# Two-layer sequence model mixing gated linear attention, softmax attention and LRU branches

A Trainium2 kernel in raw Bass, and a series of changes to it. Each change is traced through the code, then its result is given.

The kernel runs two layers over 512 tokens, with every weight unit streamed by `sync` DMAs into a ring of `RAW` = 7 slots. ACT copies each unit into one of `HI` = 3 `whi` buffers, the DVE forms the remainder in `wlo`, and the PE multiplies into two PSUM bank pairs that ACT and the DVE empty in `edge`. Between those units the engines interleave gated linear attention, softmax attention and a bidirectional LRU, which use PSUM banks 4 to 7 and shared SBUF buffers such as `l_tr`, `l_ti`, `l_a` and `l_th`. Engines are ordered only by named semaphores whose counts grow across heads, blocks and layers, while `Chain.link` makes an engine wait for its own instruction before using its result.

## The inputs

The reference program's inputs, by name, type and shape:

~~~text
x: float32 [1, 256, 1024]
c: float32 [1, 1024]
ctx: float32 [1, 256, 1024]
c_ctx: float32 [1024]
w_ada: float32 [2, 1024, 6144]
b_ada: float32 [2, 6144]
norm_gains: float32 [2, 4, 1024]
w_in: float32 [2, 1024, 9760]
gla_w_decay: float32 [2, 2, 16, 512]
gla_b_decay: float32 [2, 2, 512]
gla_norm_g: float32 [2, 1024]
att_q_norm_g: float32 [2, 128]
att_k_norm_g: float32 [2, 128]
lru_conv_w: float32 [2, 4, 1024]
lru_conv_b: float32 [2, 1024]
lru_w_gates: float32 [2, 2, 2, 8, 128, 128]
lru_b_gates: float32 [2, 2, 2, 1024]
lru_lambda: float32 [2, 2, 1024]
w_branch: float32 [2, 3, 1024, 1024]
w_out: float32 [2, 1024, 1024]
ffn_w_up: float32 [2, 1024, 5632]
ffn_conv_w: float32 [2, 3, 5632]
ffn_conv_b: float32 [2, 5632]
ffn_w_down: float32 [2, 2816, 1024]
~~~

## The kernel

This version passes the check below. Parts that the changes do not touch are left out, as marked.

~~~python
from contextlib import ExitStack
import numpy as np
import concourse.bass as bass
from concourse import mybir
F32 = mybir.dt.float32
F32R = mybir.dt.float32r
I32 = mybir.dt.int32
ALU = mybir.AluOpType
ACT = mybir.ActivationFunctionType
AX_X = mybir.AxisListType.X
P = 128
D_MODEL, SEQ, CTX, DEPTH, GRID_W = 1024, 256, 256, 2, 64
TOK = CTX + SEQ
KT = D_MODEL // P
EPS = 1e-6
HEADS, DK, DV, RANK, TEMP, CHUNK = 4, 128, 256, 16, 16.0, 64
NCH = TOK // CHUNK
AQ, AKV, HD = 8, 2, 128
BLOCKS = 8
D_FF = 2816
FT = D_FF // P
UK, UC = 4, 256
RAW, HI, LEAD = 7, 3, 2
PCOLS = {}
# ... lines 25 to 29 left out
NPAR = _at
CONSTS, READY = 20, 5
LN_EXP = "natural_log_exp_and_others"
DOWN_UNITS = -(-FT // UK)
DOWN_LAST = FT - UK * (DOWN_UNITS - 1)
LRP = 32
AK, AC = 2, 512
ADA_SUM = KT // AK
ADA_CHUNKS = DEPTH * 6 * D_MODEL // AC
ADA_UNITS = 6 * D_MODEL // AC * ADA_SUM
def UNITS_OF(name):
    return DOWN_UNITS if name == "down" else 2
PAIR_ORDER = ([("gqk", 0), ("gqk", 1), ("gv", 0), ("gqk", 2), ("gv", 1), ("gqk", 3), ("gv", 2), ("akv", 0), ("gv", 3),
# ... lines 43 to 47 left out
UNIT, PAIR_UNIT, PAIR_AT = [], [], {}
# ... lines 49 to 53 left out
NU = len(UNIT)
PAIR_UNIT.append(NU)
def first_unit(l, name, i=0):
    return PAIR_UNIT[PAIR_AT[l, name, i]]
ADA_CHUNK = [0, 2, 1, 3] + list(range(4, ADA_CHUNKS))
ADA_PAIRS = [("y", 0), ("y", 2), ("g2", 0), ("g2", 1), ("g2", 2), ("g2", 3), ("out", 0), ("out", 2)] \
    + [("up", i) for i in range(0, FT, 2)] + [("down", 0)]
ADA_RUN = {first_unit(0, n, i): 4 + k for k, (n, i) in enumerate(ADA_PAIRS)}
assert len(ADA_RUN) == ADA_CHUNKS - 4
RING, RING_W, RING_A = [], {}, {}
# ... lines 64 to 71 left out
LRU_PAIRS = 20
LRU_AT = [0, 2, 5, 7, 10, 12, 15, 17]
class Chain:
    def __init__(self, eng, sem):
        self.eng, self.sem, self.k = eng, sem, 0
    def link(self, ins):
        ins.then_inc(self.sem, 1)
        self.k += 1
        self.eng.wait_ge(self.sem, self.k)
def build(nc, xt, cvec, weights, w_ada, w_gate, w_lr, w_dec, params, rope, out):
    with ExitStack() as ctx:
        def sb(name, shape, dt=F32):
            return ctx.enter_context(nc.sbuf_tensor(name, shape, dt))
        def sem(name):
            return ctx.enter_context(nc.semaphore(name))
# ... lines 87 to 109 left out
        SLOT = 4 * TOK
        base = -(-nc.sbuf_base // 64) * 64
        slots = (nc.sbuf_usable_end - base) // SLOT
        ctx.enter_context(nc.sbuf_tensor("arena", [P, slots * TOK], F32, align_bytes=64))
        def at(name, slot, shape, dt=F32, extra=0):
            size = 4 * int(np.prod(shape[1:]))
            assert slot * SLOT + extra + size <= slots * SLOT, (name, slot, size, slots)
            return nc.alloc_sbuf_tensor_at(name, shape, dt, offset=base + slot * SLOT + extra)
        def tiles(name, slot, n, dt=F32):
            return at(name, slot, [P, n, TOK], dt)
        X, H, WR, WH, M = 0, 8, 24, 24 + 2 * RAW, 24 + 2 * RAW + 2 * HI
# ... lines 121 to 163 left out
        ps = ctx.enter_context(nc.psum_tensor("ps", [P, 8, 512], F32))
        PAIR = [ps[:, 0:2], ps[:, 2:4]]
        KEEP = keep[:].bitcast(I32)
        MOD = [mod[:, l] for l in range(DEPTH)]
# ... lines 168 to 182 left out
        s_lrw, s_wdec = sem("lr_weights_loaded"), sem("decay_weights_loaded")
        s_lrz, s_lrh, s_lrl = sem("lr_pad_zeroed"), sem("lr_hi_made"), sem("lr_lo_made")
        s_lrp, s_lr, s_amz = sem("lr_done"), sem("lr_copied"), sem("att_mask_zeroed")
        s_gz, s_ga, s_gl, s_gm = sem("decay_logits_done"), sem("abs_made"), sem("ln_made"), sem("min_made")
        s_gc, s_ge, s_go, s_qd = sem("cum_made"), sem("decay_exps_made"), sem("decayed_k_made"), sem("decayed_q_made")
        s_keT, s_keTc, s_att, s_attm = sem("keT_done"), sem("keT_copied"), sem("gla_att_done"), sem("gla_att_masked")
        s_kv, s_state, s_o = sem("kv_done"), sem("states_made"), sem("gla_o_done")
        s_ostat, s_oT, s_orstd, s_on = sem("o_rows_scaled"), sem("o_transposed"), sem("o_rstd"), sem("o_normed")
        s_prod, s_mix, s_evh, s_b = sem("product_made"), sem("mixed_made"), sem("split_hi_made"), sem("split_pairs_made")
        s_eva, s_fs = sem("centre_made"), sem("ffn_silu")
        s_asq, s_asd, s_aln = sem("att_squares"), sem("att_stat_done"), sem("att_ln_made")
        s_arstd, s_anorm, s_arot, s_arope = sem("att_rstd"), sem("att_normed"), sem("att_swapped"), sem("att_roped")
        s_sc, s_nb, s_ex = sem("scores_done"), sem("neg_max_made"), sem("probs_exped")
        s_pn, s_pt, s_ptc, s_av = sem("probs_normed"), sem("probs_transposed"), sem("probsT_copied"), sem("att_out_done")
        s_ahi, s_alo = sem("att_hi"), sem("att_lo")
        s_lz, s_ltz, s_lt, s_la2 = sem("lru_logits_done"), sem("lru_logits_taken"), sem("lru_exps_made"), sem("lru_squares")
        s_lv, s_ls, s_lh = sem("lru_v_made"), sem("lru_sqrt_made"), sem("lru_h_made")
        s_c_act, s_c_dve = sem("act_chain"), sem("dve_chain")
        s_out = sem("out_stored")
        block = ctx.enter_context(nc.Block())
        def pcol(l, name):
            a, b = PCOLS[name]
            return par[:, l, a:b]
        def c0_of(l):
            return 0 if l < DEPTH - 1 else CTX
        def segs_of(c0):
            return [s for s in range(2) if (s + 1) * CTX > c0]
        def prod_count(l, name, i):
            return 30 * l + {"r": 0, "y": 4, "up": 8}[name] + i + 1
        def split_count(l, name, i):
            return 34 * l + {"r": 0, "y": 4, "b2": 8, "up": 12}[name] + i + 1
        def mix_count(l, name, i):
            return 8 * l + {"b0": 0, "b2": 4}[name] + i + 1
        def centre_count(l, name, i):
            return (4 + FT) * l + {"lx": 0, "up": 4}[name] + i + 1
        def wait_pair_taken(eng, l, name, i):
            q = PAIR_AT[l, name, i]
            eng.wait_ge(taken[q % 2], q // 2 + 1)
        def wait_pair_used(eng, q):
            eng.wait_ge(s_used, PAIR_UNIT[q + 1])
        CHUNK_ORDER = [list(range(NCH)), [3, 2, 1, 0, 7, 6, 5, 4]]
        HSCALE = HD ** -0.5
        A_TILES = AQ + AKV
        def att_tile(t):
            return ak[:, t] if t < AKV else aq[:, t - AKV]
        def att_from(l, t):
            return 0 if t < AKV else c0_of(l)
        def att_items(l):
            ng = len(segs_of(c0_of(l)))
            return (0 if l == 0 else 16), [(h, g) for h in range(AQ) for g in range(2 - ng, 2)]
        @block.sync
        def _(sp_):
            sp_.dma_start(x[:], xt).then_inc(s_in, 16)
            for k in range(4):
                for r in (0, 2):
                    sp_.dma_start(ada_first[k][:, r], w_ada[ADA_SUM * ADA_CHUNK[k] + r]).then_inc(ada_full[k], 16)
            for n, (kind, v, r) in enumerate(RING):
                s = n % RAW
                if n >= RAW:
                    prev, pv, pr = RING[n - RAW]
                    if prev == "w":
                        sp_.wait_ge(s_used, pv + 1)
                    else:
                        sp_.wait_ge(s_round, 2 * pv + pr // 2 + 1)
                if kind == "w":
                    sp_.dma_start(wraw[s][:], weights[v]).then_inc(raw_full[s], 16)
                else:
                    sp_.dma_start(wada[s][:], w_ada[ADA_SUM * ADA_CHUNK[v] + r]).then_inc(raw_full[s], 16)
            sp_.wait_ge(s_x, KT * 2 * DEPTH)
            sp_.dma_start(out, x[:, :, CTX:TOK]).then_inc(s_out, 16)
            sp_.wait_ge(s_out, 16)
        def wait_raw(eng, n):
            eng.wait_ge(raw_full[n % RAW], 16 * (n // RAW + 1))
        @block.gpsimd
        def _(pool):
            pool.dma_start(par[:], params).then_inc(s_par, 16)
            pool.dma_start(cin[:], cvec).then_inc(s_par, 16)
            pool.dma_start(cs[:], rope).then_inc(s_par, 16)
            nc.gpsimd.memset(ident[:], 0.0).then_inc(s_const, 1)
            nc.gpsimd.memset(swap[:], 0.0).then_inc(s_const, 1)
            nc.gpsimd.memset(keep[:], 1.0).then_inc(s_const, 1)
            made = 3
            def select(v, op, fill, base, pattern, mult):
                nonlocal made
                pool.wait_ge(s_const, made)
                nc.gpsimd.affine_select(out=v, in_=v, compare_op=op, fill=fill, base=base, pattern=pattern,
                                        channel_multiplier=mult).then_inc(s_const, 1)
                made += 1
            select(ident[:], ALU.not_equal, 1.0, 0, [[-1, P]], 1)
            for off, fill in ((32, -1.0), (-32, 1.0)):
                for axis in range(2):
                    m0 = 64 * axis + (0 if off > 0 else 32)
                    select(swap[:, m0:m0 + 32], ALU.not_equal, fill, -(m0 + off), [[-1, 32]], 1)
            for d, sign in enumerate((1, -1)):
                for c in range(P // CHUNK):
                    v = keep[:, d, c * CHUNK:(c + 1) * CHUNK]
                    select(v, ALU.is_ge, 0.0, -c * CHUNK, [[0, CHUNK]], 1)
                    select(v, ALU.is_ge, 0.0, (c + 1) * CHUNK - 1, [[0, CHUNK]], -1)
                    select(v, ALU.is_ge, 0.0, sign * c * CHUNK, [[sign, CHUNK]], -sign)
            assert made == CONSTS
            for l in range(DEPTH):
                if l:
                    pool.wait_ge(s_gz, HEADS * l)
                for d in range(2):
                    pool.dma_start(wdec[d * LRP:d * LRP + RANK, :], w_dec[l, d]).then_inc(s_wdec, 16)
                if l:
                    pool.wait_ge(s_b, split_count(l - 1, "up", FT - 1))
                pool.dma_start(lrw[:], w_lr[l]).then_inc(s_lrw, 16)
                pool.wait_ge(s_on, HEADS * (l + 1))
                if l:
                    pool.wait_ge(s_red, ADA_CHUNKS)
                pool.dma_start(wgate[:], w_gate[BLOCKS * l]).then_inc(s_gate, 16)
                for n in range(BLOCKS):
                    b = BLOCKS * l + n
                    if n < BLOCKS - 1:
                        pool.wait_ge(s_lz, 2 * b + 2)
                        pool.dma_start(wgate[:], w_gate[b + 1]).then_inc(s_gate, 16)
                    pool.wait_ge(s_lt, b + 1)
                    nc.gpsimd.tensor_tensor(l_tr[:], l_a[:], l_a[:], ALU.mult).then_inc(s_la2, 1)
        @block.scalar
        def _(act):
            chain = Chain(act, s_c_act)
            link = chain.link
            A_ = nc.scalar.activation
            def hi(u):
                wait_raw(act, RING_W[u])
                if u >= HI:
                    act.wait_ge(s_used, u - HI + 1)
                A_(whi[u % HI][:], wraw[RING_W[u] % RAW][:], ACT.Copy).then_inc(s_hi, 1)
            def ev_free(l, name, i):
                if i:
                    if name == "g1":
                        wait_pair_taken(act, l, "b1", i - 1)
                    elif name in ("g0", "g2"):
# ... lines 317 to 327 left out
            def evac_first(q):
# ... lines 329 to 354 left out
                elif name in ("g0", "g1", "g2"):
                    ev_free(l, name, i)
                    A_(ev[:, :, c0:], pair_[:, :, c0:], ACT.Tanh, scale=0.5).then_inc(done, 1)
                elif name == "out":
                    A_(sqm[:, 2 * i:2 * i + 2, c0:], pair_[:, :, c0:], ACT.Square).then_inc(s_sq, 1)
# ... lines 360 to 372 left out
            def evac_second(q):
# ... lines 374 to 381 left out
                elif name == "b2":
                    act.wait_ge(s_mix, mix_count(l, "b2", i))
                    A_(mh[:, two, c0:], mixed[:, two, c0:], ACT.Copy, scale=0.5).then_inc(s_evh, 1)
                elif name == "up":
                    j = i % 2
# ... lines 387 to 390 left out
            def edge(u):
                q = UNIT[u][4] - 1 if u < NU and UNIT[u][3] == 0 else len(PAIR_UNIT) - 2 if u == NU else -1
                if q >= 0:
                    evac_first(q)
                if u + LEAD < NU:
                    hi(u + LEAD)
                if q >= 0:
                    evac_second(q)
            def rstd_made(n, c0):
                act.wait_ge(s_stat, n + 1)
                link(A_(rstd[:, c0:], ps[:, 6, c0:], ACT.Ln, scale=1.0 / D_MODEL, bias=eps[:]))
                A_(rstd[:, c0:], rstd[:, c0:], ACT.Exp, scale=-0.5).then_inc(s_rstd, 1)
            def squares_of_x(dst, ready, c0):
                for j in range(4):
                    act.wait_ge(s_x, ready + 2 * j + 2) if ready >= 0 else None
                    A_(dst[:, 2 * j:2 * j + 2, c0:], x[:, 2 * j:2 * j + 2, c0:], ACT.Square).then_inc(s_sq, 1)
            def make_h(l, n, shift, segs, src):
                for k in range(KT):
                    act.wait_ge(s_nt, KT * n + k + 1)
                    for s in segs:
                        c = slice(s * CTX, (s + 1) * CTX)
                        ins = A_(hh[:, k, c], src[:, k, c], ACT.Identity, bias=MOD[l][:, 8 * shift + k, s:s + 1])
                    ins.then_inc(s_hhi, 1)
# ... lines 414 to 420 left out
            for l in range(DEPTH):
# ... lines 422 to 431 left out
                link(A_(sp[:, 0], sp[:, 0], ACT.Ln, bias=one[:]))
                A_(sp[:, 1], pcol(l, "lam"), ACT.Relu, scale=-1.0).then_inc(s_sp, 1)
                rstd_made(4 * l, 0)
                act.wait_ge(s_lrw, 16 * (l + 1))
# ... lines 436 to 444 left out
                def decay_logs(h):
# ... lines 446 to 451 left out
                    link(A_(gl_ke[:], gl_ke[:], ACT.Exp, scale=-1.0))
                    A_(gl_ke[:], gl_ke[:], ACT.Ln, bias=one[:]).then_inc(s_gl, 1)
                def decay_exps(h):
                    n = h + HEADS * l
                    act.wait_ge(s_gc, n + 1)
                    A_(gl_ke[:], gl_ke[:], ACT.Exp, scale=1.0 / TEMP).then_inc(s_ge, 1)
                    A_(gl_ki[:], gl_c[:], ACT.Exp, scale=-1.0 / TEMP).then_inc(s_ge, 1)
                    A_(gl_ep[:], gl_c[:], ACT.Exp, scale=1.0 / TEMP).then_inc(s_ge, 1)
                def keT_copy(h):
                    act.wait_ge(s_keT, h + HEADS * l + 1)
                    A_(keT[:].rearrange("p d t k -> p d (t k)"), ps[:, 6:8], ACT.Copy).then_inc(s_keTc, 1)
                t_first = c0 // P
                def out_squares(h):
# ... lines 465 to 469 left out
                    link(A_(gstat[:, 1, t_first:], gstat[:, 0, t_first:], ACT.Ln, scale=1.0 / DV, bias=eps[:]))
                    A_(gstat[:, 1, t_first:], gstat[:, 1, t_first:], ACT.Exp, scale=-0.5).then_inc(s_orstd, 1)
                if l == 0:
                    edge(u0)
# ... lines 474 to 494 left out
                def tile_square(t):
# ... lines 496 to 498 left out
                    else:
                        wait_pair_taken(act, l, "akv", 0)
                    act.wait_ge(s_asd, n - 1) if n > 1 else None
                    A_(asq[n % 2][:, 0, att_from(l, t):], att_tile(t)[:, att_from(l, t):], ACT.Square).then_inc(s_asq, 1)
                def tile_rstd(t, bank):
                    n, c = A_TILES * l + t, att_from(l, t)
                    act.wait_ge(s_asd, n + 1)
                    act.wait_ge(s_anorm, n - 1) if n > 1 else None
                    A_(astat[n % 2][:, 0, c:], ps[:, bank, c:], ACT.Ln, scale=1.0 / HD, bias=eps[:]).then_inc(s_aln, 1)
                    act.wait_ge(s_aln, n + 1)
                    A_(astat[n % 2][:, 0, c:], astat[n % 2][:, 0, c:], ACT.Exp, scale=-0.5).then_inc(s_arstd, 1)
                n0, items = att_items(l)
                def exps(k):
                    g, b = items[k][1], k % 2
                    act.wait_ge(s_nb, n0 + k + 1)
                    for t in range(2):
                        ins = A_(prob[b][:, t, 0:(g + 1) * CTX], ps[:, 4 + t, 0:(g + 1) * CTX], ACT.Exp,
                                 scale=HSCALE, bias=nb[:, b, t:t + 1], accum_out=sums[:, b, t:t + 1])
                    ins.then_inc(s_ex, 1)
                def probT_copy(k):
                    g, b = items[k][1], k % 2
                    act.wait_ge(s_pt, n0 + k + 1)
                    A_(probT[b][:, 0:2 * g + 2], ps[:, 6:8].rearrange("p a (b c) -> p (a b) c", c=SEQ)[:, 0:2 * g + 2],
                       ACT.Copy).then_inc(s_ptc, 1)
                def out_hi(k):
                    h, g = items[k]
                    act.wait_ge(s_av, n0 + k + 1)
                    A_(bh[:, h, g * CTX:(g + 1) * CTX], ps[:, 6, 0:SEQ], ACT.Copy).then_inc(s_ahi, 1)
# ... lines 527 to 536 left out
                for h in range(AQ):
                    even, v = h % 2 == 0, ub + 9 * h // 6 + h % 2
                    first = (2 if l == 0 else 1) * h
                    for k in ((first, first + 1) if l == 0 else (first,)):
                        probT_copy(k)
                        if k + 1 < len(items):
                            exps(k + 1)
                        if k == first:
                            if even:
                                edge(v)
                            if h + 2 < AQ:
                                tile_square(AKV + h + 2)
                        out_hi(k)
                        if k == first:
                            if not even:
                                edge(v)
                            if h + 2 < AQ:
                                tile_rstd(AKV + h + 2, 7)
                        if k != first or l:
                            if even:
                                edge(v + 1)
                act.wait_ge(s_c4, l + 1)
                def lru_tanhs(n):
                    b = BLOCKS * l + n
                    act.wait_ge(s_lh, b) if b else None
                    for d in range(2):
                        act.wait_ge(s_lz, 2 * b + d + 1)
                        for g, buf in enumerate((l_tr, l_ti)):
                            t = 4 * n + 2 * d + g
                            ins = A_(buf[:, d], ps[:, 4 + 2 * d + g], ACT.Tanh, scale=0.5, bias=hbias[:, t:t + 1])
                        ins.then_inc(s_ltz, 1)
                def lru_exps(n):
                    b = BLOCKS * l + n
                    act.wait_ge(s_ltz, 2 * b + 2)
                    for d in range(2):
                        k4 = sp[:, 2, 2 * n + d:2 * n + d + 1]
                        A_(l_a[:, d], l_tr[:, d], ACT.Exp, scale=k4, bias=k4)
                        ins = A_(l_th[:, d], l_tr[:, d], ACT.Tanh, scale=k4, bias=k4)
                    ins.then_inc(s_lt, 1)
                def lru_sqrt(n):
                    act.wait_ge(s_lv, BLOCKS * l + n + 1)
                    A_(l_tr[:], l_tr[:], ACT.Sqrt, scale=-0.25).then_inc(s_ls, 1)
                u3 = first_unit(l, "g1")
                for a in range(LRU_PAIRS):
                    edge(u3 + 2 * a)
                    if a - 1 in LRU_AT:
                        lru_tanhs(LRU_AT.index(a - 1))
                    if a - 2 in LRU_AT:
                        lru_sqrt(LRU_AT.index(a - 2))
                    edge(u3 + 2 * a + 1)
                    if a - 1 in LRU_AT:
                        lru_exps(LRU_AT.index(a - 1))
                for u in range(first_unit(l, "y"), first_unit(l, "up") + 1):
                    edge(u)
                act.preload_act_table_set(LN_EXP)
                rstd_made(4 * l + 1, c0)
                squares_of_x(sqm, KT * 2 * l, c0)
# ... lines 594 to 601 left out
        def _(dve):
            chain = Chain(dve, s_c_dve)
            link = chain.link
            V = nc.vector
            def lo(u):
                dve.wait_ge(s_hi, u + 1)
                s = RING_W[u] % RAW
                V.tensor_tensor(wlo[s][:], wraw[s][:], whi[u % HI][:].bitcast(F32), ALU.subtract).then_inc(s_lo, 1)
            def copy_rows(k):
                dve.wait_ge(s_round, 2 * k + 2)
                dve.wait_ge(s_red, k) if k else None
                V.tensor_copy(ada_rows[:], ps[:, k if k < 4 else 5, :]).then_inc(s_rowc, 1)
            def take_mod(k):
                dve.wait_ge(s_red, k + 1)
                layer, t = divmod(4 * ADA_CHUNK[k], 6 * KT)
                V.tensor_tensor(mod[:, layer, t:t + 4, :], ps[:, 4, 0:8].rearrange("p (t s) -> p t s", s=2),
                                pcol(layer, "b_ada")[:, t:t + 4, None].broadcast_to([P, 4, 2]), ALU.add).then_inc(s_ada, 1)
            def gains(l, n, k0=0, k1=KT):
                m, plus = ((1, 1.0), (2, 0.0), (4, 1.0), (5, 0.0))[n]
                link(V.scalar_tensor_tensor(gmod[:, n, k0:k1], MOD[l][:, 8 * m + k0:8 * m + k1], plus,
                                            pcol(l, "gains")[:, 8 * n + k0:8 * n + k1, None].broadcast_to([P, k1 - k0, 2]),
                                            ALU.add, ALU.mult))
            def shifted(dst, src, sh, k, name, l, tile, c):
                def seg(v):
                    return v.rearrange("p (s t) -> p s t", t=CTX)[:, c // CTX:]
                o, v = seg(dst), seg(src)
                a, b = (slice(-sh, CTX), slice(0, CTX + sh)) if sh < 0 else (slice(0, CTX - sh), slice(sh, CTX))
                return V.scalar_tensor_tensor(o[:, :, a], v[:, :, b], pcol(l, name)[:, tile:tile + 1], o[:, :, a],
                                              ALU.mult, ALU.add)
            def evac_first(q):
# ... lines 632 to 645 left out
                elif name == "y":
                    wait_pair_taken(dve, l, "y", i)
                    dve.wait_ge(s_lh, BLOCKS * l + 2 * i + 2)
                    V.tensor_tensor(xc[:, two, c0:], ev[:, :, c0:], xc[:, two, c0:], ALU.mult).then_inc(s_prod, 1)
                elif name in ("b0", "b1", "b2"):
                    wait_pair_used(dve, q)
                    wait_pair_taken(dve, l, "g" + name[1], i)
                    dst = mixed[:, two, c0:] if name == "b1" else ev[:, :, c0:]
                    V.scalar_tensor_tensor(dst, ev[:, :, c0:], 1.0, pair_[:, :, c0:], ALU.add, ALU.mult).then_inc(done, 1)
                    if name != "b1":
                        wait_pair_taken(dve, l, name, i)
                        V.tensor_tensor(mixed[:, two, c0:], mixed[:, two, c0:], ev[:, :, c0:], ALU.add).then_inc(s_mix, 1)
                elif name == "up":
                    j = i % 2
# ... lines 660 to 685 left out
            def edge(u):
                q = UNIT[u][4] - 1 if u < NU and UNIT[u][3] == 0 else len(PAIR_UNIT) - 2 if u == NU else -1
                if u + LEAD - 4 in ADA_RUN:
                    copy_rows(ADA_RUN[u + LEAD - 4])
                if q >= 0:
                    evac_first(q)
                if u + LEAD < NU:
                    lo(u + LEAD)
                if u + LEAD - 6 in ADA_RUN:
                    take_mod(ADA_RUN[u + LEAD - 6])
                if q >= 0:
                    evac_second(q)
# ... lines 698 to 712 left out
            def residual(n, src, gain, segs):
                dve.wait_ge(s_rstd, n + 1)
                for k in range(KT):
# ... lines 716 to 720 left out
                    c = slice(segs[0] * CTX, TOK)
                    V.tensor_tensor(x[:, k, c], x[:, k, c], src[:, k, c], ALU.add).then_inc(s_x, 1)
            V.memset(ones[:], 1.0).then_inc(s_ready, 1)
            V.memset(one[:], 1.0).then_inc(s_ready, 1)
            V.memset(eps[:], EPS).then_inc(s_ready, 1)
            V.memset(csil32[:], 0.0).then_inc(s_ready, 1)
            link(V.memset(scanmask[:], 1.0))
            link(V.memset(scanmask[:, :, 0:1], 0.0))
            dve.wait_ge(s_const, CONSTS)
            V.tensor_reduce(pick[:], ident[:].rearrange("p (j c) -> p c j", c=32)[:, 0:2], AX_X, ALU.add).then_inc(s_ready, 1)
            dve.wait_ge(s_csil, 1)
            dve.wait_ge(s_ready, READY)
            V.tensor_copy(csil32[:, :, 0:2], csil[:]).then_inc(s_c32, 1)
            dve.wait_ge(s_par, 48)
            dve.wait_ge(s_in, 16)
            for l in range(DEPTH):
                c0, segs = c0_of(l), segs_of(c0_of(l))
                W = TOK - c0
                u0 = first_unit(l, "gqk")
                if l:
                    edge(u0)
                    residual(4 * l - 1, y2, 3, segs_of(c0_of(l - 1)))
                    dve.wait_ge(s_ada, ADA_CHUNKS)
                    for n in range(4):
                        gains(l, n)
                link(V.tensor_scalar(hbias[:], pcol(l, "b_gate"), 0.5, None, ALU.mult))
                dve.wait_ge(s_sp, l + 1)
                link(V.tensor_tensor(sp[:, 0], sp[:, 0], sp[:, 1], ALU.add))
                V.tensor_scalar(sp[:, 2], sp[:, 0], -4.0, None, ALU.mult).then_inc(s_c4, 1)
                V.memset(lrh[:].bitcast(F32), 0.0).then_inc(s_lrz, 1)
                V.memset(lrl[:].bitcast(F32), 0.0).then_inc(s_lrz, 1)
                dve.wait_ge(s_lrh, l + 1)
                lrh_, lrl_ = (v[:, :, 0:2 * LRP].rearrange("p k (d c) -> p k d c", c=LRP)[:, :, :, 0:RANK]
                              for v in (lrh, lrl))
                V.tensor_tensor(lrl_, lrw[:], lrh_.bitcast(F32), ALU.subtract).then_inc(s_lrl, 1)
                if l == 0:
                    for u in range(LEAD):
                        lo(u)
                    for half in range(2):
                        for k in (2 * half, 2 * half + 1):
                            copy_rows(k)
                            take_mod(k)
                        dve.wait_ge(s_ada, 2 * half + 2)
                        gains(0, 0, 4 * half, 4 * half + 4)
# ... lines 765 to 772 left out
                def chunks(v):
                    return v.rearrange("p (n c) -> p n c", c=CHUNK)
# ... lines 775 to 802 left out
                def decayed_q(h):
                    n = h + HEADS * l
                    dve.wait_ge(s_o, n) if n else None
                    dve.wait_ge(s_ge, n * 3 + 3)
                    q = gqk[:, h, 0:1, c0:].broadcast_to([P, 2, W])
                    V.scalar_tensor_tensor(gl_qd[:, :, c0:], q, DK ** -0.5, gl_ep[:, :, c0:], ALU.mult, ALU.mult)\
                        .then_inc(s_qd, 1)
# ... lines 810 to 821 left out
                def states(h, e):
                    n = h + HEADS * l
                    dve.wait_ge(s_kv, n * 4 + e + 1)
                    dve.wait_ge(s_state, n * 4 + e) if e else None
                    last = min(2 * e + 1, NCH - 2)
                    for p in range(2 * e, last + 1):
# ... lines 828 to 839 left out
                def scale_rows(h):
                    dve.wait_ge(s_orstd, h + HEADS * l + 1)
                    for t in range(t_first, TOK // P):
                        ins = V.tensor_scalar(go[:, t], ps[:, 4 + t // 2, DV * (t % 2):DV * (t % 2 + 1)],
                                              gstat[:, 1, t:t + 1], None, ALU.mult)
                    ins.then_inc(s_ostat, 1)
                def norm_out(h):
                    dve.wait_ge(s_oT, h + HEADS * l + 1)
                    for v in range(2):
                        ins = V.tensor_scalar(gqk[:, h, v, c0:], ps[:, 6 + v, c0:],
                                              pcol(l, "g_gla")[:, h * 2 + v:h * 2 + v + 1], None, ALU.mult)
                    ins.then_inc(s_on, 1)
                if l == 0:
                    edge(u0)
# ... lines 854 to 893 left out
                def tile_rope(t, bank):
                    n, v = A_TILES * l + t, att_tile(t)[:, CTX:]
                    dve.wait_ge(s_anorm, n + 1)
                    V.tensor_tensor(arot[n % 2][:, 1], v, cs[:, 0], ALU.mult)
                    dve.wait_ge(s_arot, n + 1)
                    link(V.tensor_tensor(arot[n % 2][:, 0], ps[:, bank, 0:SEQ], cs[:, 1], ALU.mult))
                    V.tensor_tensor(v, arot[n % 2][:, 0], arot[n % 2][:, 1], ALU.add).then_inc(s_arope, 1)
                n0, items = att_items(l)
                def row_max(k):
                    g, b = items[k][1], k % 2
                    dve.wait_ge(s_sc, n0 + k + 1)
                    link(V.tensor_reduce(mx[:, b], ps[:, 4:6, 0:(g + 1) * CTX], AX_X, ALU.max))
                    V.tensor_scalar(nb[:, b], mx[:, b], -HSCALE, None, ALU.mult).then_inc(s_nb, 1)
                def normalise(k):
                    g, b = items[k][1], k % 2
                    dve.wait_ge(s_ex, n0 + k + 1)
                    link(V.reciprocal(rsum[:, b], sums[:, b]))
                    for t in range(2):
                        v = prob[b][:, t, 0:(g + 1) * CTX]
                        ins = V.tensor_scalar(v, v, rsum[:, b, t:t + 1], None, ALU.mult)
                    ins.then_inc(s_pn, 1)
                def out_lo(k):
                    h, g = items[k]
                    c = slice(g * CTX, (g + 1) * CTX)
                    dve.wait_ge(s_ahi, n0 + k + 1)
                    V.tensor_tensor(bl[:, h, c], ps[:, 6, 0:SEQ], bh[:, h, c].bitcast(F32), ALU.subtract).then_inc(s_alo, 1)
                ua = first_unit(l, "aq", 1)
                edge(ua)
                norm_out(HEADS - 1)
                for t in range(4):
                    tile_norm(t)
                for t in range(4):
                    tile_rope(t, 4 + t)
                edge(ua + 1)
                row_max(0)
                normalise(0)
                ub = ua + 2
                for h in range(AQ):
                    even, v = h % 2 == 0, ub + 9 * h // 6 + h % 2
                    first = (2 if l == 0 else 1) * h
                    for k in ((first, first + 1) if l == 0 else (first,)):
                        if k + 1 < len(items):
                            row_max(k + 1)
                        if k == first and even:
                            edge(v)
                        if k + 1 < len(items):
                            normalise(k + 1)
                        out_lo(k)
                        if k == first:
                            if not even:
                                edge(v)
                            if h + 2 < AQ:
                                tile_norm(AKV + h + 2)
                        if k != first or l:
                            if even:
                                edge(v + 1)
                            if h + 2 < AQ:
                                tile_rope(AKV + h + 2, 7)
                def lru_v(n):
                    b = BLOCKS * l + n
                    dve.wait_ge(s_la2, b + 1)
                    V.scalar_tensor_tensor(l_tr[:], l_tr[:], 1.0, l_th[:], ALU.add, ALU.mult).then_inc(s_lv, 1)
                    link(V.scalar_tensor_tensor(l_ti[:], l_ti[:], 1.0, xc[:, n, None].broadcast_to([P, 2, TOK]),
                                                ALU.add, ALU.mult))
                def lru_h(n):
                    b = BLOCKS * l + n
                    l_h = l_th
                    dve.wait_ge(s_ls, b + 1)
                    link(V.tensor_tensor(l_ti[:], l_ti[:], l_tr[:], ALU.mult))
                    V.tensor_tensor_scan(l_h[:, 0], l_a[:, 0], l_ti[:, 0], 0.0, ALU.mult, ALU.add)
                    link(V.tensor_tensor_scan(l_h[:, 1, 0:CTX][:, ::-1], l_a[:, 1, 0:CTX][:, ::-1],
                                              l_ti[:, 1, 0:CTX][:, ::-1], 0.0, ALU.mult, ALU.add))
                    link(V.tensor_tensor_scan(l_h[:, 1, CTX:][:, ::-1], l_a[:, 1, CTX:][:, ::-1],
                                              l_ti[:, 1, CTX:][:, ::-1], l_h[:, 1, 0:1], ALU.mult, ALU.add))
                    V.tensor_tensor(xc[:, n, c0:], l_h[:, 0, c0:], l_h[:, 1, c0:], ALU.add).then_inc(s_lh, 1)
                u3 = first_unit(l, "g1")
                for a in range(LRU_PAIRS):
                    edge(u3 + 2 * a)
                    if a - 2 in LRU_AT:
                        lru_v(LRU_AT.index(a - 2))
                    edge(u3 + 2 * a + 1)
                    if a - 2 in LRU_AT:
                        lru_h(LRU_AT.index(a - 2))
                for u in range(first_unit(l, "y"), first_unit(l, "up") + 1):
                    edge(u)
                    if l == 0 and u == first_unit(0, "out", 2):
                        dve.wait_ge(s_ada, 10)
                        gains(0, 1)
                        gains(0, 2)
                residual(4 * l + 1, mixed, 1, segs)
                dve.wait_ge(s_rstd, 4 * l + 3)
                split_h(l, 2 * l + 1, 2, 3, segs, nt)
                for u in range(first_unit(l, "up") + 1, first_unit(l, "down", 3) + DOWN_UNITS):
                    edge(u)
                    if l == 0 and u == first_unit(0, "down", 1):
                        dve.wait_ge(s_ada, 12)
                        gains(0, 3)
            residual(4 * DEPTH - 1, y2, 3, segs_of(c0_of(DEPTH - 1)))
        @block.tensor
        def _(pe):
# ... lines 994 to 1003 left out
            def ada_pick(k):
                pe.wait_ge(s_rowc, k + 1)
                pe.wait_ge(s_ada, k) if k else None
                for f in range(AC // P):
                    ins = mm(ps[:, 4, 2 * f:2 * f + 2], ada_rows[:, f * P:(f + 1) * P], pick[:], start=True, stop=True)
                ins.then_inc(s_red, 1)
            def operands(name):
                if name in ("b0", "b1", "b2"):
                    return bh, bl
                return {"out": (mh, ml), "down": (fh, fl)}.get(name, (hh, hl))
            def ready(l, name, i, h):
# ... lines 1015 to 1020 left out
                elif name == "b1":
                    n0, items = att_items(l)
                    pe.wait_ge(s_alo, n0 + len(items) // 2 * (h + 1))
                elif name == "b0":
                    pe.wait_ge(s_b, split_count(l, "r", 2 * h + 1))
# ... lines 1026 to 1071 left out
            def parts(u, a, b):
                for k in range(a, b):
                    part(u + k // 6, k % 6)
            def sum_squares(n, j, src, c0):
                pe.wait_ge(s_sq, 4 * n + j + 1)
                for k in (2 * j, 2 * j + 1):
                    ins = mm(ps[:, 6, c0:], ones[:], src[:, k, c0:], start=k == 0, stop=k == KT - 1)
                if j == 3:
                    ins.then_inc(s_stat, 1)
            pe.wait_ge(s_ready, READY)
            pe.wait_ge(s_const, CONSTS)
            for l in range(DEPTH):
# ... lines 1084 to 1092 left out
                        if k:
                            ada_pick(k - 1)
                    ada_pick(3)
                t_first = c0 // P
                u0 = first_unit(l, "gqk")
                def decays(h):
                    n = h + HEADS * l
                    for d in range(2):
                        ins = mm(ps[:, 4 + d], wdec[d * LRP:d * LRP + RANK, h * DK:(h + 1) * DK],
                                 lr[d * LRP:d * LRP + RANK, :], start=True, stop=True)
                    ins.then_inc(s_gz, 1)
                def ke_transposes(h):
                    n = h + HEADS * l
                    pe.wait_ge(s_go, n * 2 + 1)
                    if n:
                        pe.wait_ge(s_on, n)
                        pe.wait_ge(s_state, 4 * n)
                    for d in range(2):
                        for t in range(TOK // P):
                            ins = nc.tensor.transpose(ps[:, 6 + d, t * P:(t + 1) * P], gl_ke[:, d, t * P:(t + 1) * P],
                                                      ident[:])
                    ins.then_inc(s_keT, 1)
                def gla_att(h):
                    n = h + HEADS * l
                    pe.wait_ge(s_go, n * 2 + 2)
                    pe.wait_ge(s_qd, n + 1)
                    pe.wait_ge(s_ostat, n) if n else None
                    for d in range(2):
                        for t in range(t_first, TOK // P):
                            c = slice(t * P, (t + 1) * P)
                            ins = mm(ps[:, 4 + d, c], gl_ki[:, d, c], gl_qd[:, d, c], start=True, stop=True)
                    ins.then_inc(s_att, 1)
                def gla_kv(h, e):
                    n = h + HEADS * l
                    pe.wait_ge(s_keTc, n + 1)
                    pe.wait_ge(s_state, n * 4 + e) if e else None
                    for d in range(2):
                        for p in range(2 * e, min(2 * e + 2, NCH - 1)):
# ... lines 1131 to 1208 left out
                def tile_stat(t, bank):
                    n, c = A_TILES * l + t, att_from(l, t)
                    pe.wait_ge(s_asq, n + 1)
                    mm(ps[:, bank, c:], ones[:], asq[n % 2][:, 0, c:], start=True, stop=True).then_inc(s_asd, 1)
                def tile_swap(t, bank):
                    n = A_TILES * l + t
                    pe.wait_ge(s_anorm, n + 1)
                    mm(ps[:, bank, 0:SEQ], swap[:], att_tile(t)[:, CTX:], start=True, stop=True).then_inc(s_arot, 1)
                def scores(k):
                    h, g = items[k]
                    pe.wait_ge(s_arope if g else s_anorm, A_TILES * l + AKV + h + 1)
                    pe.wait_ge(s_ex, n0 + k) if k else None
                    for t in range(2):
                        r0 = g * CTX + t * P
# ... lines 1223 to 1225 left out
                def transposes(k):
                    h, g = items[k]
                    b = k % 2
                    pe.wait_ge(s_pn, n0 + k + 1)
                    pe.wait_ge(s_alo, n0 + k) if k else None
                    for st in range(2 * g + 2):
                        for t in range(2):
# ... lines 1233 to 1247 left out
                out_transposes(HEADS - 1)
                pe.wait_ge(s_on, HEADS * (l + 1))
                for t in range(4):
                    tile_stat(t, 4 + t)
# ... lines 1252 to 1297 left out
                def lru_gates(n):
                    b = BLOCKS * l + n
                    if n == 0:
                        pe.wait_ge(s_alo, n0 + len(items))
                        wait_pair_taken(pe, l, "lx", 3)
                        wait_pair_taken(pe, l, "lx", 2)
                    pe.wait_ge(s_gate, 16 * (b + 1))
                    pe.wait_ge(s_ltz, 2 * b) if n else None
                    for d in range(2):
                        for g in range(2):
                            ins = mm(ps[:, 4 + 2 * d + g], wgate[:, 2 * d + g, :], xc[:, n, :], start=True, stop=True)
                        ins.then_inc(s_lz, 1)
                u3 = first_unit(l, "g1")
                for a in range(LRU_PAIRS):
                    parts(u3 + 2 * a, 0, 12)
                    if a in LRU_AT:
                        lru_gates(LRU_AT.index(a))
                pe.wait_ge(s_ltz, 2 * BLOCKS * (l + 1))
                parts(first_unit(l, "y"), 0, 48)
                parts(first_unit(l, "g2"), 0, 96)
# ... lines 1318 to 1354 left out
        def gates(n):
            return units(w_in, pair(gate0 + D_MODEL * n)[:4])
        def branches(n):
            return units(g["w_branch"][l, n], pair(0)[:4])
# ... lines 1359 to 1402 left out
def kernel(**inputs):
# ... lines 1404 to 1407 left out
    for name, a in lay_out(inputs).items():
        a = np.ascontiguousarray(a)
        arrays[f"in_{name}"] = a
        args.append(nc.dram_tensor(f"in_{name}", a.shape, mybir.dt.from_np(a.dtype), kind="ExternalInput").ap())
    args.append(nc.dram_tensor("out_x", (P, KT, SEQ), F32, kind="ExternalOutput").ap())
# ... lines 1413 to 1417 left out
~~~

## The check

Each version is built for the chip and then run in the instruction-level simulator with its race detector on. The run must end, and the outputs must be finite and agree with the reference within bounds. A version can fail by a data race (a PSUM bank conflict among them), a semaphore race, a deadlock, NaN or inf, wrong values, a read of memory that it has not written, or a refusal by the build. The simulator fills memory that was never written with NaN and refuses most reads of bytes that still belong to an earlier tile.

## Change 1, to the kernel above

~~~diff
--- before.py
+++ after.py
@@ -569,13 +569,13 @@
                     b = BLOCKS * l + n
                     act.wait_ge(s_ltz, 2 * b + 2)
                     for d in range(2):
-                        k4 = sp[:, 2, 2 * n + d:2 * n + d + 1]
+                        k4, k2 = (sp[:, j, 2 * n + d:2 * n + d + 1] for j in (2, 1))
                         A_(l_a[:, d], l_tr[:, d], ACT.Exp, scale=k4, bias=k4)
-                        ins = A_(l_th[:, d], l_tr[:, d], ACT.Tanh, scale=k4, bias=k4)
+                        ins = A_(l_th[:, d], l_tr[:, d], ACT.Tanh, scale=k2, bias=k2)
                     ins.then_inc(s_lt, 1)
                 def lru_sqrt(n):
-                    act.wait_ge(s_lv, BLOCKS * l + n + 1)
-                    A_(l_tr[:], l_tr[:], ACT.Sqrt, scale=-0.25).then_inc(s_ls, 1)
+                    act.wait_ge(s_lt, BLOCKS * l + n + 1)
+                    A_(l_tr[:], l_th[:], ACT.Sqrt, scale=-0.25).then_inc(s_ls, 1)
                 u3 = first_unit(l, "g1")
                 for a in range(LRU_PAIRS):
                     edge(u3 + 2 * a)
~~~

The Tanh in `lru_exps` takes its scale and bias from `sp[:, 1]`, and `lru_sqrt` now waits on `s_lt` and reads `l_th` into `l_tr`. Two things are to be checked: whether `sp[:, 1]` holds the coefficient that the later use of `l_th` requires, and whether the Sqrt's write of `l_tr` is ordered against the accesses to `l_tr` by GpSimd and `lru_v`.

ACT fills `sp[:, 1]` with `ACT.Relu` of `-lam`; the DVE adds it into `sp[:, 0]` and writes -4.0 times the sum only to `sp[:, 2]`. So `k2` is never negative, and with `l_tr` a tanh above -1, `l_th` is never negative either. The Sqrt scales it by -0.25, so its argument is never positive. That is a fault of values.

GpSimd waits for `s_lt` at `b + 1`, writes `l_a * l_a` into `l_tr` and raises `s_la2`. `lru_v` waits for `s_la2`, rewrites `l_tr` and raises `s_lv`. The Sqrt used to wait for `s_lv`, which ordered it after both writers. It now waits for `s_lt` at the same `b + 1`, a count that ACT's own last Tanh raises.

For block 0 that count of 1 releases GpSimd and the Sqrt together. `s_la2` is awaited only by `lru_v`, and ACT no longer awaits `s_lv`, so nothing orders the two writes of `l_tr`. The race detector meets this at the first Sqrt, before any output is compared.

Verdict: it fails with a data race.

Result: the version failed with a data race.

~~~text
RaceCondition: Single-core race (core 0)
WRITE(l_tr_118) without proper synchronization with prior op WRITE(l_tr_118) which is Pool instruction #34, but this WRITE is only synchronized with Pool instructions through #28.
Prior Instruction I-1065 :  PL TensorTensor wait:S[lru_exps_made]>=1 out=[dt.float32@l_tr_118_set:[[1024, 128], [1, 1024]]] in=[dt.float32@l_a_120_set:[[1024, 128], [1, 1024]], dt.float32@l_a_120_set:[[1024, 128], [1, 1024]]] op=AluOpType.mult  update:S[lru_squares]++1
Current Instruction I-1651 : ACT Activation wait:S[lru_exps_made]>=1 out=[dt.float32@l_tr_118_set:[[1024, 128], [1, 1024]]] in=[dt.float32@l_th_121_set:[[1024, 128], [1, 1024]], 0, -0.25, 0] func=ActivationFunctionType.Sqrt  update:S[lru_sqrt_made]++1
~~~

## Change 2, to the kernel above

~~~diff
--- before.py
+++ after.py
@@ -195,8 +195,8 @@
         s_sc, s_nb, s_ex = sem("scores_done"), sem("neg_max_made"), sem("probs_exped")
         s_pn, s_pt, s_ptc, s_av = sem("probs_normed"), sem("probs_transposed"), sem("probsT_copied"), sem("att_out_done")
         s_ahi, s_alo = sem("att_hi"), sem("att_lo")
-        s_lz, s_ltz, s_lt, s_la2 = sem("lru_logits_done"), sem("lru_logits_taken"), sem("lru_exps_made"), sem("lru_squares")
-        s_lv, s_ls, s_lh = sem("lru_v_made"), sem("lru_sqrt_made"), sem("lru_h_made")
+        s_lz, s_ltz, s_lt = sem("lru_logits_done"), sem("lru_logits_taken"), sem("lru_exps_made")
+        s_lin, s_ls, s_lh = sem("lru_inputs_made"), sem("lru_sqrt_made"), sem("lru_h_made")
         s_c_act, s_c_dve = sem("act_chain"), sem("dve_chain")
         s_out = sem("out_stored")
         block = ctx.enter_context(nc.Block())
@@ -297,8 +297,6 @@
                     if n < BLOCKS - 1:
                         pool.wait_ge(s_lz, 2 * b + 2)
                         pool.dma_start(wgate[:], w_gate[b + 1]).then_inc(s_gate, 16)
-                    pool.wait_ge(s_lt, b + 1)
-                    nc.gpsimd.tensor_tensor(l_tr[:], l_a[:], l_a[:], ALU.mult).then_inc(s_la2, 1)
         @block.scalar
         def _(act):
             chain = Chain(act, s_c_act)
@@ -558,24 +556,27 @@
                 act.wait_ge(s_c4, l + 1)
                 def lru_tanhs(n):
                     b = BLOCKS * l + n
-                    act.wait_ge(s_lh, b) if b else None
-                    for d in range(2):
-                        act.wait_ge(s_lz, 2 * b + d + 1)
-                        for g, buf in enumerate((l_tr, l_ti)):
+                    act.wait_ge(s_lin, b) if b else None
+                    for g, buf in enumerate((l_tr, l_ti)):
+                        if g and b:
+                            act.wait_ge(s_lh, b)
+                        for d in range(2):
+                            act.wait_ge(s_lz, 2 * b + d + 1) if g == 0 else None
                             t = 4 * n + 2 * d + g
                             ins = A_(buf[:, d], ps[:, 4 + 2 * d + g], ACT.Tanh, scale=0.5, bias=hbias[:, t:t + 1])
-                        ins.then_inc(s_ltz, 1)
+                            if g:
+                                ins.then_inc(s_ltz, 1)
                 def lru_exps(n):
                     b = BLOCKS * l + n
                     act.wait_ge(s_ltz, 2 * b + 2)
                     for d in range(2):
-                        k4 = sp[:, 2, 2 * n + d:2 * n + d + 1]
+                        k4, k2 = (sp[:, j, 2 * n + d:2 * n + d + 1] for j in (2, 1))
                         A_(l_a[:, d], l_tr[:, d], ACT.Exp, scale=k4, bias=k4)
-                        ins = A_(l_th[:, d], l_tr[:, d], ACT.Tanh, scale=k4, bias=k4)
+                        ins = A_(l_th[:, d], l_tr[:, d], ACT.Tanh, scale=k2, bias=k2)
                     ins.then_inc(s_lt, 1)
                 def lru_sqrt(n):
-                    act.wait_ge(s_lv, BLOCKS * l + n + 1)
-                    A_(l_tr[:], l_tr[:], ACT.Sqrt, scale=-0.25).then_inc(s_ls, 1)
+                    act.wait_ge(s_lt, BLOCKS * l + n + 1)
+                    A_(l_tr[:], l_th[:], ACT.Sqrt, scale=-0.25).then_inc(s_ls, 1)
                 u3 = first_unit(l, "g1")
                 for a in range(LRU_PAIRS):
                     edge(u3 + 2 * a)
@@ -746,6 +747,7 @@
                 link(V.tensor_scalar(hbias[:], pcol(l, "b_gate"), 0.5, None, ALU.mult))
                 dve.wait_ge(s_sp, l + 1)
                 link(V.tensor_tensor(sp[:, 0], sp[:, 0], sp[:, 1], ALU.add))
+                V.tensor_scalar(sp[:, 1], sp[:, 0], -2.0, None, ALU.mult)
                 V.tensor_scalar(sp[:, 2], sp[:, 0], -4.0, None, ALU.mult).then_inc(s_c4, 1)
                 V.memset(lrh[:].bitcast(F32), 0.0).then_inc(s_lrz, 1)
                 V.memset(lrl[:].bitcast(F32), 0.0).then_inc(s_lrz, 1)
@@ -949,17 +951,18 @@
                                 edge(v + 1)
                             if h + 2 < AQ:
                                 tile_rope(AKV + h + 2, 7)
-                def lru_v(n):
-                    b = BLOCKS * l + n
-                    dve.wait_ge(s_la2, b + 1)
-                    V.scalar_tensor_tensor(l_tr[:], l_tr[:], 1.0, l_th[:], ALU.add, ALU.mult).then_inc(s_lv, 1)
+                def lru_in(n):
+                    dve.wait_ge(s_ltz, 2 * (BLOCKS * l + n) + 2)
                     link(V.scalar_tensor_tensor(l_ti[:], l_ti[:], 1.0, xc[:, n, None].broadcast_to([P, 2, TOK]),
                                                 ALU.add, ALU.mult))
+                def lru_v(n):
+                    dve.wait_ge(s_ls, BLOCKS * l + n + 1)
+                    link(V.scalar_tensor_tensor(l_tr[:], l_a[:], 1.0, l_tr[:], ALU.add, ALU.mult))
                 def lru_h(n):
                     b = BLOCKS * l + n
                     l_h = l_th
-                    dve.wait_ge(s_ls, b + 1)
-                    link(V.tensor_tensor(l_ti[:], l_ti[:], l_tr[:], ALU.mult))
+                    V.tensor_tensor(l_ti[:], l_ti[:], l_tr[:], ALU.mult).then_inc(s_lin, 1)
+                    dve.wait_ge(s_lin, b + 1)
                     V.tensor_tensor_scan(l_h[:, 0], l_a[:, 0], l_ti[:, 0], 0.0, ALU.mult, ALU.add)
                     link(V.tensor_tensor_scan(l_h[:, 1, 0:CTX][:, ::-1], l_a[:, 1, 0:CTX][:, ::-1],
                                               l_ti[:, 1, 0:CTX][:, ::-1], 0.0, ALU.mult, ALU.add))
@@ -972,6 +975,8 @@
                     if a - 2 in LRU_AT:
                         lru_v(LRU_AT.index(a - 2))
                     edge(u3 + 2 * a + 1)
+                    if a - 1 in LRU_AT:
+                        lru_in(LRU_AT.index(a - 1))
                     if a - 2 in LRU_AT:
                         lru_h(LRU_AT.index(a - 2))
                 for u in range(first_unit(l, "y"), first_unit(l, "up") + 1):
~~~

The GpSimd squaring is dropped, the square-root factor is rebuilt from `l_a` and a Tanh scaled by `sp[:, 1]`, and the input product moves into `lru_in`. Two things are to be checked: whether `s_lin` and `s_lh` keep `lru_tanhs` from overwriting `l_tr` and `l_ti` before their last readers finish, and whether `s_c4` covers the write of `sp[:, 1]` that the Tanh reads.

For block `b - 1`, `lru_v` rewrites `l_tr` from `l_a` and the root, and `lru_h` multiplies `l_ti` by it; that multiplication is the last reader of `l_tr` and raises `s_lin` to `b`. `lru_tanhs` waits for `s_lin` at `b` before its `g` = 0 writes to `l_tr`. The scans read `l_ti` afterwards, and the sum into `xc` raises `s_lh` to `b`; the `g` = 1 writes wait for that. Each buffer has its own wait, after its last reader. The `s_lh` wait also precedes the next `lru_exps`, which rewrites `l_a` and `l_th`.

The DVE links the sum in `sp[:, 0]`, so that read of `sp[:, 1]` is complete, then writes `sp[:, 1]` and next `sp[:, 2]`, which raises `s_c4`. The Trainium skill's PSUM page states that VectorE's queue is strict FIFO and that an increment attached to an engine instruction fires on its completion, so `s_c4` comes after both writes. ACT waits for `s_c4` at `l + 1` before any LRU work.

With `k2` half of `k4`, `(l_a + 1) * sqrt(-0.25 * l_th)` equals half of `sqrt(1 - l_a * l_a)`, the factor that the recurrence needs.

Verdict: it passes the check.

Result: the version passed the check.

## Change 3, on top of change 2

~~~diff
--- before.py
+++ after.py
@@ -975,8 +975,6 @@
                     if a - 2 in LRU_AT:
                         lru_v(LRU_AT.index(a - 2))
                     edge(u3 + 2 * a + 1)
-                    if a - 1 in LRU_AT:
-                        lru_in(LRU_AT.index(a - 1))
                     if a - 2 in LRU_AT:
                         lru_h(LRU_AT.index(a - 2))
                 for u in range(first_unit(l, "y"), first_unit(l, "up") + 1):
~~~

The DVE loop no longer calls `lru_in`, whose definition stays in place. Two things are to be checked: whether `l_ti` holds the gated product with `xc` when `lru_h` multiplies it by `l_tr`, and whether the remaining wait on `s_ls` orders the DVE's first access to `l_ti` after the writes of `lru_tanhs`.

`lru_tanhs` writes `l_ti` as the tanh of half the logits with `hbias` added. In the version it starts from, `lru_in` turns that into `(l_ti + 1.0) * xc[:, n]`, twice the gate times the branch input; it is the only printed line that brings `xc` into `l_ti`. Without the call, `lru_h` multiplies the bare tanh by `l_tr`, and the three scans accumulate that. `xc[:, n, :]` then acts on the scans only through the gate matmuls of `lru_gates`, and a negative tanh enters as a negative input.

The order still holds. `lru_h` follows `lru_v`, which waits for `s_ls` at `BLOCKS * l + n + 1`. ACT raises that count in `lru_sqrt`, after `lru_exps` has waited for `s_ltz` at `2 * b + 2`, the completion of both `g` = 1 writes to `l_ti`. The counts of `s_lin` and `s_lh` are unchanged, so no wait is left without its raise.

The run therefore ends without a race, but the sum stored in `xc[:, n, c0:]` is a recurrence over the wrong input. `evac_first` multiplies it into the "y" branch, and the output disagrees with the reference.

Verdict: it gives wrong values.

Result: the version gave wrong values.

~~~text
output 0 (1, 256, 1024): relative error 1.622e-01 (under 2e-2 is asked for); farthest at (0, 7, 420): -1.9091559648513794 for -3.744739055633545
~~~
